# A change to a kernel

A Trainium2 kernel in raw Bass. Each change is traced through the code before it is run; then its result is given, and at the end why.

## The inputs

From the reference program:

~~~python
D_MODEL = 1024
BATCH = 1
SEQ = 256
DEPTH = 1
POOL_WINDOWS = (2, 4, 8, 16)
POOL_GROUPS = 4
POOL_GROUP_DIM = 128
POOL_WIDTH = POOL_GROUPS * POOL_GROUP_DIM
SB_HEADS = 8
SB_HEAD_DIM = 64
SB_WIDTH = SB_HEADS * SB_HEAD_DIM
Q_BLOCK = 128
IN_COLS = POOL_WIDTH + 3 * SB_WIDTH + 2 * D_MODEL
N_EXPERTS = 32
TOP_K = 4
D_EXPERT = D_MODEL
SWIGLU_LIMIT = 7.0
SWIGLU_ALPHA = 1.702
EXPERT_BLOCK = 256
EPS = 1e-6
kernel_name = "hybrid_pool_stickbreaking_moe_block"
_drawn_inputs = setup_inputs
def setup_inputs(seed: int = 0) -> dict:
    key = jax.random.key(seed)
    ks = jax.random.split(key, 20)
    f32 = jnp.float32
    nrm = lambda k, shape, fan_in: jax.random.normal(k, shape, f32) * (fan_in ** -0.5)
    L = DEPTH
    return {
        "x": jax.random.normal(ks[0], (BATCH, SEQ, D_MODEL), f32),
        "norm1_g": 1.0 + 0.05 * jax.random.normal(ks[1], (L, D_MODEL), f32),
        "w_in": nrm(ks[2], (L, D_MODEL, IN_COLS), D_MODEL),
        "q_norm_g": 1.0 + 0.05 * jax.random.normal(ks[3], (L, SB_HEAD_DIM), f32),
        "k_norm_g": 1.0 + 0.05 * jax.random.normal(ks[4], (L, SB_HEAD_DIM), f32),
        "w_pool_grp": nrm(ks[5], (L, POOL_GROUPS, POOL_GROUP_DIM, POOL_GROUP_DIM), POOL_GROUP_DIM),
        "pool_scale": 1.0 + 0.1 * jax.random.normal(ks[6], (L, POOL_WIDTH), f32),
        "w_pool_up": nrm(ks[7], (L, POOL_WIDTH, D_MODEL), POOL_WIDTH),
        "w_attn_up": nrm(ks[8], (L, SB_WIDTH, D_MODEL), SB_WIDTH),
        "w_out": nrm(ks[9], (L, D_MODEL, D_MODEL), D_MODEL),
        "norm2_g": 1.0 + 0.05 * jax.random.normal(ks[10], (L, D_MODEL), f32),
        "w_router": nrm(ks[11], (L, D_MODEL, N_EXPERTS), D_MODEL),
        "b_router": 0.01 * jax.random.normal(ks[12], (L, N_EXPERTS), f32),
        "w_gate_up": nrm(ks[13], (L, N_EXPERTS, D_MODEL, 2 * D_EXPERT), D_MODEL),
        "b_gate_up": 0.01 * jax.random.normal(ks[14], (L, N_EXPERTS, 2 * D_EXPERT), f32),
        "w_down": nrm(ks[15], (L, N_EXPERTS, D_EXPERT, D_MODEL), D_EXPERT),
        "b_down": 0.01 * jax.random.normal(ks[16], (L, N_EXPERTS, D_MODEL), f32),
    }
def setup_inputs(seed=0):
    import zlib
    import numpy as np
    out = dict(_drawn_inputs(seed))
    spreads = {}
    factors = {'b_router': 3.474, 'b_gate_up': 8.0, 'b_down': 8.0, 'q_norm_g': 3.04}
    for name, (base, spread) in spreads.items():
        noise = np.random.default_rng([zlib.crc32(name.encode()), seed]).standard_normal(out[name].shape)
        drawn = base * np.exp(spread * noise) if base else spread * noise
        out[name] = __import__('jax').numpy.asarray(drawn.astype(out[name].dtype))
    for name, factor in factors.items():
        out[name] = (out[name] * factor).astype(out[name].dtype)
    return out
~~~

## The kernel

This version passes the check below. Parts that the changes do not touch are left out, as marked.

~~~python
from contextlib import ExitStack
import concourse.bass as bass
from concourse import mybir
P = 128
ALU = mybir.AluOpType
ACT = mybir.ActivationFunctionType
F32 = mybir.dt.float32
F32R = mybir.dt.float32r
BF16 = mybir.dt.bfloat16
I32 = mybir.dt.int32
U32 = mybir.dt.uint32
AX_X = mybir.AxisListType.X
WINDOWS = (2, 4, 8, 16)
TOP_K = 4
# ... lines 15 to 17 left out
FAR = 1000.0
MASKED = -1.0e30
def hybrid_block_kernel(nc, x, norm1_g, w_in, q_norm_g, k_norm_g, w_pool_grp, pool_scale, w_pool_up,
                        w_attn_up, w_out, norm2_g, w_router, b_router, w_gate_up, b_gate_up, w_down,
                        b_down, out):
    D = x.shape[2]
    S = x.shape[1]
    T = S // P
    KD = D // P
    E = w_router.shape[2]
    HD = q_norm_g.shape[1]
    HEADS = w_attn_up.shape[1] // HD
    PAIRS = HEADS // 2
    G = len(WINDOWS)
    BLK = 512
    FH = D // 2
    SLOTS = 64
    MAX_OVER = S * TOP_K // SLOTS
    ITEMS = E + MAX_OVER
    COLS = ITEMS + 2
# ... lines 38 to 40 left out
    PAD = max(WINDOWS)
# ... lines 42 to 46 left out
    with ExitStack() as ctx:
        def sb(name, shape, dt=F32):
            return ctx.enter_context(nc.sbuf_tensor(name, shape, dt))
        def sem(name):
            return ctx.enter_context(nc.semaphore(name))
        ring_at = (nc.sbuf_base + 31) // 32 * 32
# ... lines 53 to 58 stand in the diff
        bias_up = sb("bias_up", [3 * E, 2 * D], BF16)
        bias_down = sb("bias_down", [3 * E, D], BF16)
        ident = sb("ident", [P, P])
        iota64 = sb("iota64", [P, SLOTS])
        ones_bf = sb("ones_bf", [P, P], BF16)
        below_bf = sb("below_bf", [P, P], BF16)
# ... lines 65 to 68 left out
        tiny = sb("tiny", [P, 48])
        pos_item = sb("pos_item", [P, T, COLS])
        gate_item = sb("gate_item", [P, T, COLS])
        item_sel = sb("item_sel", [3 * E, COLS], BF16)
        sel_item = sb("sel_item", [3 * E, 2, SLOTS], BF16)
# ... lines 74 to 87 left out
        NRAW, NHI, BW = 5, 2, KD * BLK
        HW = BW // 2
        HI_AT, PR_AT = 6, 5
# ... lines 91 to 95 left out
        mix_in = nc.alloc_sbuf_tensor_at("mix_in", [P, 2, 2, PAIRS, S], F32R, offset=ring_at + PR_AT * BW * 4)
        act_in = nc.alloc_sbuf_tensor_at("act_in", [P, 2, KD, S], F32R, offset=scratch_at)
        w_hi_f = [w[:].bitcast(F32) for w in w_hi]
        mix_f = mix_in[:].rearrange("p a b c n -> p (a b) (c n)").bitcast(F32)
        scratch = down_ring[:].rearrange("p a b c -> p (a b c)")
        x_sb = carve(area_x, 0, T, D)
        out_sb = gate_ring[:, 4:8, FH:2 * FH]
        act_f = act_in[:].rearrange("p a k n -> p a (k n)").bitcast(F32)
        hT = carve(scratch, 0, KD, S)
        kT = carve(scratch, 4096, PAIRS, S)
        x1 = carve(scratch, 4096, T, D)
# ... lines 107 to 112 stand in the diff
        mid_down = carve(scratch, 7168, D, dt=BF16)[0:E]
        rest = carve(scratch, 2048, T, D)
        UW = PAD + S
        uT = carve(area_m, 0, G, UW)
# ... lines 117 to 120 left out
        sumA = carve(area_m, 1088, G, UW)
        sumB = carve(area_m, 2176, G, UW)
# ... lines 123 to 129 left out
        from_key = carve(area_m, 6848, P)
        minus = carve(area_m, 6976, P)
        ident_bf = carve(area_m, 7104, P, dt=BF16)
        mask_bf = carve(area_m, 7168, P, dt=BF16)
        inv_count = carve(area_m, 7232, G, PAD)
        parts = carve(area_m, 0, T, 3 * D, dt=BF16)
# ... lines 136 to 141 left out
        r_top = carve(area_m, 5824, T, 8)
        r_idx = carve(area_m, 5840, T, 8, dt=U32)
        r_idf = carve(area_m, 5856, T, 8)
        r_p = carve(area_m, 5872, T, 8)
        r_s = carve(area_m, 5888, 8)
        r_eq = carve(area_m, 5896, T * TOP_K, E)
        r_eqp = carve(area_m, 6152, T * TOP_K, E)
        r_sel = carve(area_m, 6408, T, E, dt=BF16)
        r_pos = carve(area_m, 6440, T, E)
        r_iota = carve(area_m, 6504, E)
# ... lines 152 to 171 left out
        bank = [ctx.enter_context(nc.psum_tensor(f"bank{i}", [P, 512], F32)) for i in range(8)]
        acc, (glu_b, lin_b, y_b, t_b) = bank[0:4], bank[4:8]
# ... lines 174 to 182 left out
        s_const = sem("constants_done")
        s_pool = sem("pool_order")
        s_dve, s_dve2 = sem("dve_order"), sem("dve_loop_order")
        s_act = sem("act_order")
        s_sumsq, s_mean, s_rstd = sem("sumsq_done"), sem("mean_done"), sem("rstd_done")
        s_xT, s_hTh, s_hT = sem("x_transposed"), sem("xT_hi"), sem("xT_ready")
        s_block0, s_diag, s_spread, s_spreadv = ([sem(f"first_block_loaded{c}") for c in range(1 + KD // 2)],
                                                 sem("rstd_on_diagonal"), sem("rstd_spread"), sem("rstd_rows_ready"))
        s_rows, s_cols = sem("rows_transposed"), sem("cols_ready")
# ... lines 192 to 198 stand in the diff
        s_hnT, s_hT2, s_hT3 = sem("x1_transposed"), sem("router_in_by_dve"), sem("router_in_by_act")
        s_back, s_sum = sem("x1_back_in_sum"), sem("moe_sum_done")
# ... lines 201 to 203 left out
        s_soft, s_softe = sem("softmax_in"), sem("softmax_exp")
        s_sel, s_cnt = sem("selection_ready"), sem("ranks_done")
        s_p1, s_rest = sem("part_cast"), sem("rest_ready")
        s_parts, s_parts_b = sem("third_part_of_first_tile"), sem("third_part_of_second_tile")
        s_tab, s_tabv = sem("table_matmuls"), sem("table_steps")
        s_cast, s_left, s_bready = sem("bias_part_cast"), sem("bias_rest_left"), sem("biases_split")
        s_oTT, s_gates = sem("by_expert_ready"), sem("gates_ready")
        s_table, s_ids = sem("pairs_counted"), sem("experts_listed")
        s_sela, s_selb = sem("selector_a_ready"), sem("selector_b_ready")
# ... lines 213 to 217 left out
        s_sr, s_glu, s_sig = sem("swiglu_read"), sem("glu_ready"), sem("sigmoid_ready")
# ... lines 219 to 260 left out
        def head_bank(h):
            return 2 * (h // 2 % 3) + h % 2
# ... lines 263 to 267 left out
        def _(sp):
# ... lines 269 to 339 left out
            for b in (10, 11):
                for h in range(2):
                    if b == 11 and h == 0:
                        sp.wait_ge(s_bready, 1)
# ... lines 344 to 347 left out
            sp.wait_ge(s_lg, T)
            load_down(0, 0)
# ... lines 350 to 356 stand in the diff
                load_gate_rows(2, SLOT[0][j], j)
            for half in range(2):
# ... lines 359 to 409 left out
        def _(pool):
            order = [0]
            def link(ins):
                order[0] += 1
                ins.then_inc(s_pool, 1)
                pool.wait_ge(s_pool, order[0])
# ... lines 416 to 446 left out
            power(tiny[:, 4:6], tiny[:, 2:4], T).then_inc(s_rstd, 1)
# ... lines 448 to 454 left out
            power(tiny[:, 4:5], tiny[:, 2:3], 1).then_inc(s_rstd, 1)
            pool.wait_ge(s_rstd, 4)
            pool.wait_ge(s_wo, 2 * T)
            pool.wait_ge(s_bready, 1)
# ... lines 459 to 466 left out
            power(tiny[:, 5:6], tiny[:, 3:4], 1).then_inc(s_rstd, 1)
            pool.wait_ge(s_rstd, 5)
            pool.wait_ge(s_p1, T + 1)
            QW = D // 4
            for q in range(4):
                nc.gpsimd.tensor_tensor(parts[:, 0, 2 * D + q * QW:2 * D + (q + 1) * QW],
                                        rest[:, 0, q * QW:(q + 1) * QW],
                                        parts[:, 0, D + q * QW:D + (q + 1) * QW], ALU.subtract).then_inc(s_parts, 1)
            pool.wait_ge(s_parts, 4)
        N_CONST = 16
        @block.scalar
        def _(act):
            act.dma_start(rows[ROW_G1:ROW_G1 + KD, :], norm1_g[0].rearrange("(k p) -> k p", p=P)).then_inc(s_g1, 16)
            for r, src in ((ROW_G2, norm2_g), (ROW_PS, pool_scale)):
                n = src.shape[1] // P
                act.dma_start(rows[r:r + n, :], src[0].rearrange("(k p) -> k p", p=P)).then_inc(s_rw, 16)
# ... lines 483 to 488 stand in the diff
                    if b >= NHI:
                        act.wait_ge(*used(b - NHI, h))
# ... lines 491 to 496 left out
            for n in range(1 + KD // 2):
                if n >= 2:
                    split(0, slice(n, n + 1))
                for k in range(KD)[FIRST_CHUNKS[n]]:
# ... lines 501 to 504 left out
                    nc.scalar.activation(act_in[:, 0, k, :], xT_of(k), ACT.Copy,
                                         scale=cols[:, ROW_G1 + k:ROW_G1 + k + 1]).then_inc(s_hTh, 1)
                if n < 2:
                    split(0, slice(n, n + 1))
                if n >= 3:
                    t = n - 3
                    act.wait_ge(s_x[t], 16)
                    nc.scalar.activation(carve(scratch, 4096, T, D)[:, t], x_sb[:, t],
                                         ACT.Square, accum_out=tiny[:, t:t + 1]).then_inc(s_sumsq, 1)
            split(1)
            for n in range(2):
                for t in range(T):
# ... lines 517 to 519 left out
                    nc.scalar.activation(squares[:, t], bank[PROJ[n] + t][:], ACT.Square).then_inc(s_sumsq, 1)
                split(2 + n)
            act.wait_ge(s_rstd, 1)
            for t in range(T):
                act.wait_ge(s_proj, 5 + t)
                nc.scalar.activation(vn[:, t], bank[PROJ[2] + t][:], ACT.Copy, scale=tiny[:, 4 + t:5 + t]) \
# ... lines 526 to 531 stand in the diff
                        if h >= 2:
                            act.wait_ge(s_o, h - 1)
# ... lines 534 to 555 stand in the diff
                                         ACT.Sigmoid).then_inc(s_sigp, 1)
                if n in HI_OF:
                    split(*HI_OF[n])
                if n == 9:
                    act.wait_ge(s_bias, 32)
                    nc.scalar.activation(bias_down[0:E, :], stage_down, ACT.Copy).then_inc(s_cast, 1)
                if n == 11:
                    nc.scalar.activation(bias_up[0:E, :], stage_up, ACT.Copy).then_inc(s_cast, 1)
                if n == 17:
                    act.wait_ge(s_left, 1)
                    nc.scalar.activation(mid_down, stage_down, ACT.Copy).then_inc(s_cast, 1)
                if name == "mix":
                    act.wait_ge(s_unit, n + 1)
                    act.wait_ge(s_cols2, 1)
                    for g in (2 * j, 2 * j + 1):
                        nc.scalar.activation(mix_in[:, 0, 0, g, :], bank[6 + n % 2][:, (g % 2) * S:(g % 2 + 1) * S],
                                             ACT.Copy, scale=cols[:, ROW_PS + g:ROW_PS + g + 1]).then_inc(s_half, 1)
# ... lines 573 to 581 left out
            nc.scalar.activation(mid_up, stage_up, ACT.Copy).then_inc(s_cast, 1)
# ... lines 583 to 588 left out
            last.then_inc(s_bready, 1)
            for t in range(T):
# ... lines 591 to 595 left out
                for k in range(KD // 2, KD):
                    nc.scalar.activation(hT[:, k, t * P:(t + 1) * P], bank[5 + 2 * t][:, (k % 4) * P:(k % 4 + 1) * P],
                                         ACT.Copy, scale=cols[:, ROW_G2 + k:ROW_G2 + k + 1]).then_inc(s_hT3, 1)
# ... lines 599 to 607 stand in the diff
            act.wait_ge(s_soft, 1)
            nc.scalar.activation(r_p, r_p, ACT.Exp).then_inc(s_softe, 1)
            def pair(i):
                for half in range(2):
                    act.wait_ge(s_glu, 2 * i + (half + 1))
                    nc.scalar.activation(sig, glu, ACT.Sigmoid, scale=ALPHA).then_inc(s_sig, 1)
# ... lines 614 to 624 left out
            nc.scalar.activation(o_T, t_b[0:E, :].rearrange("p (a n) -> p a n", n=P), ACT.Copy).then_inc(s_oTT, 1)
            act.wait_ge(s_glu, 1)
            nc.scalar.activation(sig, glu, ACT.Sigmoid, scale=ALPHA).then_inc(s_sig, 1)
            act.wait_ge(s_ptp, 1)
            nc.scalar.activation(place_T.rearrange("p a b -> p (a b)"), y_b[:, 0:T * P], ACT.Copy).then_inc(s_pt, 1)
            act.wait_ge(s_glu, 2)
            nc.scalar.activation(sig, glu, ACT.Sigmoid, scale=ALPHA).then_inc(s_sig, 1)
# ... lines 632 to 643 left out
            nc.scalar.activation(sig, glu, ACT.Sigmoid, scale=ALPHA).then_inc(s_sig, 1)
# ... lines 645 to 650 left out
            nc.scalar.activation(sig, glu, ACT.Sigmoid, scale=ALPHA).then_inc(s_sig, 1)
# ... lines 652 to 659 left out
        def _(dve):
            order = [0]
            def link(ins):
                order[0] += 1
                ins.then_inc(s_dve, 1)
                dve.wait_ge(s_dve, order[0])
            def tt(o, a, b, op):
                return nc.vector.tensor_tensor(o, a, b, op)
# ... lines 668 to 684 left out
            for n in range(1 + KD // 2):
                if n >= 2:
                    split(0, slice(n, n + 1))
                for k in range(KD)[FIRST_CHUNKS[n]]:
                    dve.wait_ge(s_hTh, k + 1 if k < 2 else k // 2 * 2 + 2)
                    nc.vector.scalar_tensor_tensor(out=act_in[:, 1, k, :], in0=xT_of(k),
                                                   scalar=cols[:, ROW_G1 + k:ROW_G1 + k + 1],
                                                   in1=act_f[:, 0, k * S:(k + 1) * S], op0=ALU.mult,
                                                   op1=ALU.subtract).then_inc(s_hT, 1)
# ... lines 694 to 706 left out
            for n, dst in enumerate((qn, kn)):
# ... lines 708 to 716 left out
                if n == 0:
                    dve.wait_ge(s_spread, 1)
                    nc.vector.tensor_copy(cols[:, KD:NROWS], bank[1][:, S + KD:S + NROWS]).then_inc(s_cols2, 1)
                    nc.vector.tensor_scalar(rstd_rows, bank[1][:, 0:S], -1.0, None, ALU.mult).then_inc(s_spreadv, 1)
# ... lines 721 to 729 left out
            for b in range(2):
                dve.wait_ge(s_tr, 1)
                nc.vector.tensor_scalar(qT[:, 2 * b:2 * b + 2, :], bank[TR[0] + b][:].rearrange("p (a n) -> p a n", n=S),
                                        cols[:, ROW_Q:ROW_Q + 1], float(HD) ** -0.5, ALU.mult, ALU.mult) \
                    .then_inc(s_qk, 1)
            split(3, ONE)
            dve.wait_ge(s_tr, 2)
            for b in range(2):
# ... lines 738 to 748 stand in the diff
                tt(act_in[:, 1, 2 * j:2 * j + 2, :], gate_p[:, 2 * j:2 * j + 2, :],
# ... lines 750 to 755 stand in the diff
                        if h >= 2:
# ... lines 757 to 769 stand in the diff
                    dve.wait_ge(s_unit, n + 1)
                    if j == 0:
                        dve.wait_ge(s_spreadv, 1)
                    tt(uT[:, 2 * j:2 * j + 2, PAD:], both, scale, ALU.mult).then_inc(s_ev, 1)
                    if j == 1:
                        dve.wait_ge(s_ev, n + 1)
                        src = uT
                        for level in range(G):
                            dst = (sumA, sumB)[level % 2]
                            step = 1 << level
# ... lines 780 to 792 stand in the diff
                    tt(gate_p[:, k:k + 2, :], both, scale, ALU.mult).then_inc(s_ev, 1)
                elif name == "mix":
# ... lines 795 to 800 left out
                elif name == "pool_up":
# ... lines 802 to 804 left out
                    tt(v, both, v, ALU.mult).then_inc(s_ev, 1)
                elif name.startswith("ga"):
                    dve.wait_ge(s_unit, n + 1)
                    k = 4 * int(name[2]) + 2 * j
                    tt(gate_a[:, k:k + 2, :], both, scale, ALU.mult).then_inc(s_ev, 1)
# ... lines 810 to 813 left out
                if name == "attn_up":
# ... lines 815 to 817 left out
                    tt(v, both, v, ALU.mult).then_inc(s_ev, 1)
                    dve.wait_ge(s_ev, n + 1)
                    tt(m, m, v, ALU.add).then_inc(s_mf, 1)
# ... lines 821 to 834 left out
            def mean_square(t):
                dve.wait_ge(s_sumsq, 7 + t)
                mean(3 + t, (tiny[:, 2 + t:3 + t], tiny[:, t:t + 1]), D)
            def router_in(t):
                dve.wait_ge(s_hnT, t + 1)
# ... lines 840 to 850 stand in the diff
                link(nc.vector.scalar_tensor_tensor(out=r_lg[:, t], in0=bank[4 + 2 * t][:, 0:E],
                                                    scalar=tiny[:, 4 + t:5 + t], in1=router_b[:], op0=ALU.mult,
# ... lines 853 to 883 stand in the diff
                tt(place_bf.rearrange("p t (j s) -> p t j s", s=SLOTS),
                   iota64[:].unsqueeze(1).unsqueeze(1).to_broadcast([P, T, 2, SLOTS]),
                   pos_item[:, :, at].unsqueeze(3).to_broadcast([P, T, 2, SLOTS]), ALU.is_equal).then_inc(s_onehot, 1)
            def gated(at):
# ... lines 888 to 906 stand in the diff
            dve.wait_ge(s_softe, 1)
            link(nc.vector.tensor_reduce(r_s[:, 0:T], r_p[:, :, 0:TOP_K], AX_X, ALU.add))
            link(nc.vector.reciprocal(r_s[:, 0:T], r_s[:, 0:T]))
# ... lines 910 to 1016 left out
            for half in range(2):
# ... lines 1018 to 1021 left out
                nc.vector.tensor_scalar(glu, glu_b[:], LIMIT, None, ALU.min).then_inc(s_glu, 1)
                nc.vector.tensor_scalar(lin, lin_b[:], LIMIT, -LIMIT, ALU.min, ALU.max).then_inc(s_sr, 1)
                dve.wait_ge(s_glu, n1)
                dve.wait_ge(s_sr, n1 + 1)
# ... lines 1026 to 1029 left out
                tt(lin, lin, sig, ALU.mult).then_inc(s_actr, 1)
# ... lines 1031 to 1037 left out
        def _(pe):
            def mm(o, lhsT, rhs, start):
                return nc.tensor.matmul(o, lhsT, rhs, start=start, stop=True, skip_group_check=True)
# ... lines 1041 to 1046 stand in the diff
                pe.wait_ge(s_x[t], 16)
                for k in range(KD):
                    last = nc.tensor.transpose(xT_of(k)[:, t * P:(t + 1) * P], x_sb[:, t, k * P:(k + 1) * P], ident[:])
                    if t == T - 1 and (k == 0 or k % 2):
                        last.then_inc(s_xT, 1)
                if t == 0:
                    pe.wait_ge(s_g1, 16)
                    nc.tensor.transpose(bank[4][:, 0:KD], rows[0:KD], ident[0:KD, 0:KD]).then_inc(s_rows, 1)
# ... lines 1055 to 1059 left out
            def weights(b, h, at, n):
                at = 2 * at + h * n if b == 0 else at + h * HW
# ... lines 1062 to 1101 left out
            def transposed(src, b, count):
                pe.wait_ge(s_qkn, count)
# ... lines 1104 to 1111 left out
            pe.wait_ge(s_const, 5)
            pe.wait_ge(s_rw, 16 * 4)
            mm(bank[1][:, 0:S], minus, rstd_diag, True)
            nc.tensor.transpose(bank[1][:, S:S + NROWS], rows[0:NROWS], ident[0:NROWS, 0:NROWS]).then_inc(s_spread, 1)
            project(1, bank[PROJ[1]:PROJ[1] + T], no_wait, s_proj)
            pe.wait_ge(s_spreadv, 1)
            transposed(qn, TR[0], T)
# ... lines 1119 to 1127 stand in the diff
                        for half in range(2):
                            h = 2 * (t - 2) + half
                            o = bank[head_bank(h)][half * HD:(half + 1) * HD, :]
                            last = mm(o[:, key * P:S], vn[:, key, h * HD:(h + 1) * HD],
# ... lines 1132 to 1143 stand in the diff
                    heads = [(bank[head_bank(2 * t + half)], slice(half * HD, (half + 1) * HD)) for half in range(2)]
                    for o, r in heads:
                        mm(o[:, 0:S], kT[r, t, 0:P], qT[r, t, :], True)
                    for o, r in heads:
                        mm(o[:, S:S + P], kT[r, t, P:S], qT[r, t, P:S], False)
# ... lines 1149 to 1154 stand in the diff
                for half in range(2):
                    dst = o[:, half * S:(half + 1) * S]
                    if name == "mix":
                        if n == 4 and half == 0:
                            pe.wait_ge(s_dT, 1)
# ... lines 1160 to 1163 left out
                    if name in ("pool_up", "attn_up"):
                        which = name == "attn_up"
                        if j == 0 and half == 0:
                            pe.wait_ge(s_oT, HEADS) if which else unit_wait(pe, 5)
# ... lines 1168 to 1205 left out
                        x1_transposed(0)
                last.then_inc(s_wo, 1)
            router(0, range(0, KD // 2))
# ... lines 1209 to 1243 stand in the diff
                for t in range(T):
                    nc.tensor.transpose(t_b[0:E, t * P:(t + 1) * P], r_pos[:, t], ident[:])
                    last = nc.tensor.transpose(t_b[0:E, (T + t) * P:(T + t + 1) * P], gate_item[:, t, 0:E], ident[:])
# ... lines 1247 to 1252 left out
            def blocks_before():
                pe.wait_ge(s_tabv, 1)
                mm(y_b[0:1, 128:129], o_neg[:, 0:1], o_cnt[:, 0:1], False)
                mm(y_b[0:E, 64:64 + MAX_OVER], below_bf[0:E, 0:E], o_cbf, False).then_inc(s_tab, 1)
            def over_items():
# ... lines 1258 to 1265 left out
                mm(y_b[0:1, 192:192 + MAX_OVER], o_neg[:, 0:1], o_sel[:, 1], False).then_inc(s_tab, 1)
# ... lines 1267 to 1270 left out
            def gate_up(i, half, ks, after={}, first=False):
                for k in ks:
# ... lines 1273 to 1280 left out
                    for b, m in ((glu_b, 0), (lin_b, 1)):
                        for c in range(2):
                            lo = m * D + c * FH
                            last = mm(b[c * SLOTS:(c + 1) * SLOTS, :], hT_items[:, k, half * SLOTS:(half + 1) * SLOTS],
                                      gate_ring[:, s, lo:lo + FH], False)
# ... lines 1286 to 1295 stand in the diff
                    lo = c // 2 * 2 * P
                    last = nc.tensor.transpose(t_b[:, c * P:(c + 1) * P], lin[:, lo + c % 2:lo + 2 * P:2], ident[:])
                last.then_inc(s_aps, 1)
            def down(to, src, weight, ks):
# ... lines 1300 to 1307 left out
            def pair(i):
                for half in range(2):
                    n0 = 2 * i + half
                    slots = slice(half * SLOTS, (half + 1) * SLOTS)
                    if half == 0:
                        pe.wait_ge(s_sela, i + 1)
                    else:
                        pe.wait_ge(s_selb, i + 1)
                    pe.wait_ge(s_sr, n0 + 1)
# ... lines 1317 to 1373 left out
            def first_odd(k):
                if k == 0:
                    pe.wait_ge(s_early, 16 * (NDOWN // 2))
# ... lines 1377 to 1386 stand in the diff
            bias(glu_b, 1, bias_up, 0)
            bias(lin_b, 1, bias_up, D)
# ... lines 1389 to 1404 left out
            pe.wait_ge(s_sr, 3)
# ... lines 1406 to 1488 left out
~~~

## The check

Each version is built for the chip and then run in the instruction-level simulator with its race detector on. The run must end, and the outputs must be finite and agree with the reference within bounds. A version can fail by a data race, a semaphore race, a deadlock, NaN or inf, wrong values, a read of memory that it has not written, or a refusal by the build. The simulator fills memory that was never written with NaN and refuses most reads of bytes that still belong to an earlier tile.

## Change 1, to the kernel above

~~~diff
--- before.py
+++ after.py
@@ -53,6 +53,7 @@
         gate_ring = sb("gate_ring", [P, NSLOT, 2 * D])
         scratch_at = (nc.sbuf_base + 31) // 32 * 32
         down_ring = sb("down_ring", [P, NDOWN, 2, D])
+        early_at = (nc.sbuf_base + 31) // 32 * 32
         early_down = sb("early_down", [P, NDOWN // 2, 2, D])
         area_x = sb("area_x", [P, 2 * D])
         area_m = sb("area_m", [P, 7360])
@@ -107,6 +108,10 @@
         squares = carve(scratch, 6144, 2, BLK)
         soft = carve(scratch, 6144, 2, 384)
         spos = carve(scratch, 6912, 2, 384)
+        sp_hi = nc.alloc_sbuf_tensor_at("sp_hi", [P, 2, 384], F32R, offset=early_at)
+        sp_lo = nc.alloc_sbuf_tensor_at("sp_lo", [P, 2, 384], F32R, offset=early_at + 768 * 4)
+        from_key_r = nc.alloc_sbuf_tensor_at("from_key_r", [P, P], F32R, offset=early_at + 1536 * 4)
+        sp_hi_f = sp_hi[:].bitcast(F32)
         rstd_rows = carve(scratch, 7680, S)
         rstd_diag = carve(scratch, 7936, S)
         stage_down = carve(scratch, 6144, D)[0:E]
@@ -192,7 +197,8 @@
         s_proj, s_first = sem("projected"), sem("first_half_projected")
         s_qkn, s_vn, s_tr, s_qk = sem("qk_normed"), sem("v_ready"), sem("qk_transposed"), sem("qk_ready")
         s_dT = sem("pool_diff_ready")
-        s_z, s_ln, s_sp = sem("scores_done"), sem("ln_done"), sem("softplus_done")
+        s_z, s_ln, s_sp = sem("scores_done"), sem("ln_done"), sem("softplus_parts")
+        s_spf = sem("softplus_steps")
         s_acc, s_prob, s_o = sem("logprob_done"), sem("prob_done"), sem("attn_done")
         s_oh, s_oT, s_mrg = sem("attnT_hi"), sem("attnT_ready"), sem("merged_ready")
         s_wo, s_x1 = sem("out_proj_done"), sem("x1_ready")
@@ -350,7 +356,7 @@
             sp.wait_ge(s_back, 2 * T)
             load_down(0, 2)
             sp.wait_ge(s_parts, 4)
-            sp.wait_ge(s_parts_b, 1)
+            sp.wait_ge(s_parts_b, 2)
             load_down(0, 1)
             for j in range(2):
                 sp.wait_ge(s_gu, j + 1)
@@ -483,6 +489,8 @@
             for r, src in ((ROW_Q, q_norm_g), (ROW_K, k_norm_g)):
                 act.dma_start(rows[r:r + 1, :].rearrange("o (h d) -> o h d", d=HD),
                               src.unsqueeze(1).to_broadcast([1, 2, HD])).then_inc(s_rw, 16)
+            act.wait_ge(s_const, 1)
+            nc.scalar.activation(tiny[:, 10:11], ident[:, 0:1], ACT.Copy)
             def split(b, which=slice(0, None)):
                 for lo, n, number in pieces(b)[which]:
                     h = lo // HW
@@ -526,6 +534,20 @@
                     .then_inc(s_vn, 1)
             for n, (name, j) in enumerate(UNITS):
                 t = STEP.get(n, -1)
+                if 0 <= t - 2 < PAIRS:
+                    for h in (2 * (t - 2), 2 * (t - 2) + 1):
+                        act.wait_ge(s_o, h + 1)
+                        r = slice(h % 2 * HD, (h % 2 + 1) * HD)
+                        nc.scalar.activation(mix_in[r, 1, 0, h // 2, :], bank[head_bank(h)][r, 0:S], ACT.Copy) \
+                            .then_inc(s_oh, 1)
+                if 0 <= t < PAIRS:
+                    for h in (2 * t, 2 * t + 1):
+                        act.wait_ge(s_z, h + 1)
+                        if h >= 2:
+                            act.wait_ge(s_spf, 2 * (h - 2) + 1)
+                        nc.scalar.activation(soft[:, h % 2], bank[head_bank(h)][:, 0:384], ACT.Abs).then_inc(s_act, 1)
+                        act.wait_ge(s_act, 2 * h + 1)
+                        nc.scalar.activation(soft[:, h % 2], soft[:, h % 2], ACT.Exp, scale=-1.0).then_inc(s_act, 1)
                 if 0 <= t - 1 < PAIRS:
                     for h in (2 * (t - 1), 2 * (t - 1) + 1):
                         act.wait_ge(s_acc, h + 1)
@@ -534,22 +556,10 @@
                         nc.scalar.activation(attn_prob[:, h % 2], bank[head_bank(h)][:, 0:384], ACT.Exp) \
                             .then_inc(s_prob, 1)
                 if 0 <= t < PAIRS:
-                    for h in (2 * t, 2 * t + 1):
-                        act.wait_ge(s_z, h + 1)
-                        if h >= 2:
-                            act.wait_ge(s_sp, h - 1)
-                        nc.scalar.activation(soft[:, h % 2], bank[head_bank(h)][:, 0:384], ACT.Abs).then_inc(s_act, 1)
-                        act.wait_ge(s_act, 2 * h + 1)
-                        nc.scalar.activation(soft[:, h % 2], soft[:, h % 2], ACT.Exp, scale=-1.0).then_inc(s_act, 1)
                     act.wait_ge(s_act, 4 * t + 4)
                     for h in (2 * t, 2 * t + 1):
                         nc.scalar.activation(soft[:, h % 2], soft[:, h % 2], ACT.Ln, bias=1.0).then_inc(s_ln, 1)
-                if 0 <= t - 2 < PAIRS:
-                    for h in (2 * (t - 2), 2 * (t - 2) + 1):
-                        act.wait_ge(s_o, h + 1)
-                        r = slice(h % 2 * HD, (h % 2 + 1) * HD)
-                        nc.scalar.activation(mix_in[r, 1, 0, h // 2, :], bank[head_bank(h)][r, 0:S], ACT.Copy) \
-                            .then_inc(s_oh, 1)
+                    nc.scalar.activation(tiny[:, 11:12], ident[:, 0:1], ACT.Exp)
                 if n == 8:
                     act.wait_ge(s_ev, 8)
                     nc.scalar.activation(gate_p.rearrange("p a b -> p (a b)"), gate_p.rearrange("p a b -> p (a b)"),
@@ -599,9 +609,12 @@
                 act.wait_ge(s_rstd, 4 + t)
                 nc.scalar.activation(parts[:, t, 0:D], x1[:, t], ACT.Copy, scale=tiny[:, 4 + t:5 + t]) \
                     .then_inc(s_p1, 1)
-            for t in range(T):
-                act.wait_ge(s_rest, t + 1)
-                nc.scalar.activation(parts[:, t, D:2 * D], rest[:, t], ACT.Copy).then_inc(s_p1, 1)
+            act.wait_ge(s_rest, 2)
+            nc.scalar.activation(parts[:, 0, D:2 * D], rest[:, 0], ACT.Copy).then_inc(s_p1, 1)
+            for n in range(2):
+                act.wait_ge(s_rest, 3 + n)
+                nc.scalar.activation(parts[:, 1, D + n * FH:D + (n + 1) * FH], rest[:, 1, n * FH:(n + 1) * FH],
+                                     ACT.Copy).then_inc(s_p1, 1)
             for t in range(T):
                 for n in range(2):
                     nc.scalar.activation(acc[2 * t + n][:], x1[:, t, n * FH:(n + 1) * FH], ACT.Copy).then_inc(s_back, 1)
@@ -738,11 +751,21 @@
                 nc.vector.tensor_scalar(kT[:, 2 * b:2 * b + 2, :], bank[TR[1] + b][:].rearrange("p (a n) -> p a n", n=S),
                                         cols[:, ROW_K:ROW_K + 1], None, ALU.mult).then_inc(s_qk, 1)
             split(3, TWO)
+            dve.wait_ge(s_const, 4)
+            link(nc.vector.tensor_copy(from_key_r[:], from_key))
             for v in (uT, sumA, sumB):
                 link(nc.vector.memset(v[:, :, 0:PAD], 0.0))
             def bias_rest(count, stage, part):
                 dve.wait_ge(s_cast, count)
                 tt(stage, stage, part, ALU.subtract).then_inc(s_left, 1)
+            def window_means():
+                for g, w in enumerate(WINDOWS):
+                    s = (sumA, sumB)[g % 2][:, g]
+                    link(tt(s[:, 0:PAD], s[:, PAD:2 * PAD], inv_count[:, g, :], ALU.mult))
+                    nc.vector.scalar_tensor_tensor(out=uT[:, g, 2 * PAD:], in0=s[:, 2 * PAD:], scalar=1.0 / w,
+                                                   in1=uT[:, g, 2 * PAD:], op0=ALU.mult, op1=ALU.subtract)
+                    link(tt(uT[:, g, PAD:2 * PAD], s[:, 0:PAD], uT[:, g, PAD:2 * PAD], ALU.subtract))
+                nc.vector.memset(tiny[:, 7:8], 0.0).then_inc(s_dT, 1)
             def merged_rest(j):
                 dve.wait_ge(s_mhi, j + 1)
                 dve.wait_ge(s_mf, j + 1)
@@ -750,6 +773,12 @@
                    carve(act_f[:, 0, :], 2 * j * S, 2, S), ALU.subtract).then_inc(s_mrg, 1)
             for n, (name, j) in enumerate(UNITS):
                 t = STEP.get(n, -1)
+                if 0 <= t - 2 < PAIRS:
+                    for h in (2 * (t - 2), 2 * (t - 2) + 1):
+                        dve.wait_ge(s_oh, h + 1)
+                        r = slice(h % 2 * HD, (h % 2 + 1) * HD)
+                        tt(mix_in[r, 1, 1, h // 2, :], bank[head_bank(h)][r, 0:S],
+                           mix_f[r, 2, h // 2 * S:(h // 2 + 1) * S], ALU.subtract).then_inc(s_oT, 1)
                 if 0 <= t < PAIRS:
                     for h in (2 * t, 2 * t + 1):
                         dve.wait_ge(s_ln, h + 1)
@@ -757,13 +786,13 @@
                             dve.wait_ge(s_acc, h - 1)
                         nc.vector.scalar_tensor_tensor(out=spos[:, h % 2], in0=bank[head_bank(h)][:, 0:384],
                                                        scalar=0.0, in1=soft[:, h % 2], op0=ALU.max,
-                                                       op1=ALU.add).then_inc(s_sp, 1)
-                if 0 <= t - 2 < PAIRS:
-                    for h in (2 * (t - 2), 2 * (t - 2) + 1):
-                        dve.wait_ge(s_oh, h + 1)
-                        r = slice(h % 2 * HD, (h % 2 + 1) * HD)
-                        tt(mix_in[r, 1, 1, h // 2, :], bank[head_bank(h)][r, 0:S],
-                           mix_f[r, 2, h // 2 * S:(h // 2 + 1) * S], ALU.subtract).then_inc(s_oT, 1)
+                                                       op1=ALU.add).then_inc(s_spf, 1)
+                        dve.wait_ge(s_spf, 2 * h + 1)
+                        nc.vector.tensor_copy(sp_hi[:, h % 2], spos[:, h % 2]).then_inc(s_spf, 1)
+                        dve.wait_ge(s_spf, 2 * h + 2)
+                        tt(sp_lo[:, h % 2], spos[:, h % 2], sp_hi_f[:, h % 2], ALU.subtract).then_inc(s_sp, 1)
+                if n == 2:
+                    window_means()
                 both = bank[6 + n % 2][:].rearrange("p (a n) -> p a n", n=S)
                 scale = rstd_rows.unsqueeze(1).to_broadcast([P, 2, S])
                 if name == "u":
@@ -780,13 +809,6 @@
                             link(tt(dst[:, level:, PAD:], src[:, level:, PAD:], src[:, level:, PAD - step:UW - step],
                                     ALU.add))
                             src = dst
-                        for g, w in enumerate(WINDOWS):
-                            s = (sumA, sumB)[g % 2][:, g]
-                            link(tt(s[:, 0:PAD], s[:, PAD:2 * PAD], inv_count[:, g, :], ALU.mult))
-                            nc.vector.scalar_tensor_tensor(out=uT[:, g, 2 * PAD:], in0=s[:, 2 * PAD:], scalar=1.0 / w,
-                                                           in1=uT[:, g, 2 * PAD:], op0=ALU.mult, op1=ALU.subtract)
-                            link(tt(uT[:, g, PAD:2 * PAD], s[:, 0:PAD], uT[:, g, PAD:2 * PAD], ALU.subtract))
-                        nc.vector.memset(tiny[:, 7:8], 0.0).then_inc(s_dT, 1)
                 elif name.startswith("gp"):
                     dve.wait_ge(s_unit, n + 1)
                     k = 4 * int(name[2]) + 2 * j
@@ -840,11 +862,14 @@
                 tt(hT[:, 0:KD // 2, t * P:(t + 1) * P], bank[4 + 2 * t][:].rearrange("p (a n) -> p a n", n=P),
                    cols[:, ROW_G2:ROW_G2 + KD // 2].unsqueeze(2).to_broadcast([P, KD // 2, P]), ALU.mult) \
                     .then_inc(s_hT2, 1)
-            def remainder(t):
-                dve.wait_ge(s_p1, t + 1)
-                nc.vector.scalar_tensor_tensor(out=rest[:, t], in0=x1[:, t], scalar=tiny[:, 4 + t:5 + t],
-                                               in1=parts[:, t, 0:D], op0=ALU.mult, op1=ALU.subtract) \
+            def remainder(t, n):
+                cut = slice(n * FH, (n + 1) * FH)
+                nc.vector.scalar_tensor_tensor(out=rest[:, t, cut], in0=x1[:, t, cut], scalar=tiny[:, 4 + t:5 + t],
+                                               in1=parts[:, t, cut], op0=ALU.mult, op1=ALU.subtract) \
                     .then_inc(s_rest, 1)
+            def third_part(t, n):
+                tt(parts[:, t, 2 * D + n * FH:2 * D + (n + 1) * FH], rest[:, t, n * FH:(n + 1) * FH],
+                   parts[:, t, D + n * FH:D + (n + 1) * FH], ALU.subtract).then_inc(s_parts_b, 1)
             def top(t):
                 dve.wait_ge(s_lg, t + 1)
                 dve.wait_ge(s_rstd, 4 + t)
@@ -853,31 +878,45 @@
                                                     op1=ALU.add))
                 link(nc.vector.max(r_top[:, t], r_lg[:, t]))
                 link(nc.vector.max_index(r_idx[:, t], r_top[:, t], r_lg[:, t]))
+            eq4 = r_eq.rearrange("p (t r) e -> p t r e", r=TOP_K)
+            eqp4 = r_eqp.rearrange("p (t r) e -> p t r e", r=TOP_K)
+            def chosen(t):
+                dve.wait_ge(s_const, N_CONST)
+                link(tt(eq4[:, t], r_iota.unsqueeze(1).to_broadcast([P, TOP_K, E]),
+                        r_idx[:, t, 0:TOP_K].unsqueeze(2).to_broadcast([P, TOP_K, E]), ALU.is_equal))
+                with nc.allow_low_precision(reason="sums of four zeros and ones, at most one of them a one"):
+                    nc.vector.tensor_reduce(r_sel[:, t], eq4[:, t].rearrange("p r e -> p e r"), AX_X, ALU.add) \
+                        .then_inc(s_sel, 1)
+            def selector(half, col, signal):
+                nc.vector.tensor_copy(sel_item[:, half, :], item_sel[:, col].to_broadcast([3 * E, SLOTS])) \
+                    .then_inc(signal, 1)
+            dve.wait_ge(s_const, 11)
+            selector(0, slice(0, 1), s_sela)
+            selector(1, slice(1, 2), s_selb)
+            nc.vector.memset(pos_item[:, :, ITEMS:], -FAR)
+            nc.vector.memset(gate_item[:, :, ITEMS:], 0.0)
             add_x(0, 0)
             add_x(0, 1)
             add_x(1, 0).then_inc(s_x1, 1)
             mean_square(0)
             router_in(0)
             add_x(1, 1).then_inc(s_x1, 1)
-            remainder(0)
+            dve.wait_ge(s_p1, 1)
+            remainder(0, 0)
+            remainder(0, 1)
             mean_square(1)
             router_in(1)
             top(0)
-            remainder(1)
+            chosen(0)
+            nc.vector.memset(tiny[:, 7:8], 0.0).then_inc(s_sr, 1)
+            dve.wait_ge(s_p1, 2)
+            remainder(1, 0)
             top(1)
-            dve.wait_ge(s_const, N_CONST)
-            eq4 = r_eq.rearrange("p (t r) e -> p t r e", r=TOP_K)
-            eqp4 = r_eqp.rearrange("p (t r) e -> p t r e", r=TOP_K)
-            link(tt(eq4, r_iota.unsqueeze(1).unsqueeze(1).to_broadcast([P, T, TOP_K, E]),
-                    r_idx[:, :, 0:TOP_K].unsqueeze(3).to_broadcast([P, T, TOP_K, E]), ALU.is_equal))
-            with nc.allow_low_precision(reason="sums of four zeros and ones, at most one of them a one"):
-                nc.vector.tensor_reduce(r_sel, eq4.rearrange("p t r e -> p t e r"), AX_X, ALU.add).then_inc(s_sel, 1)
-            tt(r_p, r_top, r_top[:, :, 0:1].to_broadcast([P, T, 8]), ALU.subtract).then_inc(s_soft, 1)
-            nc.vector.memset(pos_item[:, :, ITEMS:], -FAR)
-            nc.vector.memset(gate_item[:, :, ITEMS:], 0.0)
-            dve.wait_ge(s_sel, 1)
+            chosen(1)
+            remainder(1, 1)
+            dve.wait_ge(s_sel, T)
             dve.wait_ge(s_cnt, 1)
-            link(nc.vector.scalar_tensor_tensor(out=r_pos, in0=lin_b[:, 0:T * E].rearrange("p (t e) -> p t e", e=E),
+            link(nc.vector.scalar_tensor_tensor(out=r_pos, in0=t_b[:, 0:T * E].rearrange("p (t e) -> p t e", e=E),
                                                 scalar=FAR, in1=r_sel, op0=ALU.add, op1=ALU.mult))
             link(nc.vector.tensor_scalar(pos_item[:, :, 0:E], r_pos, FAR, None, ALU.subtract))
             def places(at):
@@ -888,19 +927,16 @@
                 tt(place_g.rearrange("p t (j s) -> p t j s", s=SLOTS),
                    place_bf.rearrange("p t (j s) -> p t j s", s=SLOTS),
                    gate_item[:, :, at].unsqueeze(3).to_broadcast([P, T, 2, SLOTS]), ALU.mult).then_inc(s_place, 1)
-            def selector(half, col, signal):
-                nc.vector.tensor_copy(sel_item[:, half, :], item_sel[:, col].to_broadcast([3 * E, SLOTS])) \
-                    .then_inc(signal, 1)
             def evacuate_gather(r, banks=(t_b, y_b)):
                 src = banks[r][:].rearrange("p (a n) -> p a n", n=P)
                 g = pair_gain[:, 4 * r:4 * r + 4].unsqueeze(2).to_broadcast([P, 4, P])
                 tt(hT_items[:, 4 * r:4 * r + 4, :], src, g, ALU.mult).then_inc(s_gev, 1)
             places(slice(0, 2))
-            nc.vector.memset(tiny[:, 7:8], 0.0).then_inc(s_sr, 1)
-            dve.wait_ge(s_p1, 2 * T)
-            tt(parts[:, 1, 2 * D:3 * D], rest[:, 1], parts[:, 1, D:2 * D], ALU.subtract).then_inc(s_parts_b, 1)
-            selector(0, slice(0, 1), s_sela)
-            selector(1, slice(1, 2), s_selb)
+            dve.wait_ge(s_p1, 4)
+            third_part(1, 0)
+            dve.wait_ge(s_p1, 5)
+            third_part(1, 1)
+            tt(r_p, r_top, r_top[:, :, 0:1].to_broadcast([P, T, 8]), ALU.subtract).then_inc(s_soft, 1)
             dve.wait_ge(s_gps, 1)
             dve.wait_ge(s_g2, 16)
             evacuate_gather(0)
@@ -1041,6 +1077,9 @@
             def run_idle(to, count):
                 for _ in range(count):
                     mm(to[:, 0:P], ident[:], ident[:], True)
+            def run_beside(count):
+                for _ in range(count):
+                    mm(t_b[:, P:2 * P], ident[:], ident[:], False)
             pe.wait_ge(s_const, 1)
             run_idle(bank[7], 6)
             for t in range(T):
@@ -1119,9 +1158,10 @@
             project(2, bank[PROJ[2]:PROJ[2] + T], no_wait, s_proj, lambda: transposed(kn, TR[1], 2 * T))
             pe.wait_ge(s_const, 7)
             pe.wait_ge(s_qk, 4)
-            pe.wait_ge(s_vn, T)
             for n, (name, j) in enumerate(UNITS):
                 t = STEP.get(n, -1)
+                if t == 2:
+                    pe.wait_ge(s_vn, T)
                 if 0 <= t - 2 < PAIRS:
                     pe.wait_ge(s_prob, 2 * (t - 2) + 2)
                     for key in range(T):
@@ -1132,12 +1172,6 @@
                                       attn_prob[:, half, key * S:(key + 1) * S - key * P], key == 0)
                             if key == T - 1:
                                 last.then_inc(s_o, 1)
-                if 0 <= t - 1 < PAIRS:
-                    for h in (2 * (t - 1), 2 * (t - 1) + 1):
-                        pe.wait_ge(s_sp, h + 1)
-                        o, s = bank[head_bank(h)], spos[:, h % 2]
-                        mm(o[:, 0:S + P], from_key, s, False)
-                        mm(o[:, P:S], minus, s[:, S:S + P], False).then_inc(s_acc, 1)
                 if 0 <= t < PAIRS:
                     if t >= 3:
                         pe.wait_ge(s_oT, 2 * (t - 3) + 2)
@@ -1149,6 +1183,13 @@
                     for o, r in heads:
                         mm(o[:, 0:P], ident_bf, mask_bf, False)
                         mm(o[:, S:S + P], ident_bf, mask_bf, False).then_inc(s_z, 1)
+                if 0 <= t - 1 < PAIRS:
+                    for h in (2 * (t - 1), 2 * (t - 1) + 1):
+                        pe.wait_ge(s_sp, h + 1)
+                        o = bank[head_bank(h)]
+                        mm(o[:, 0:S + P], from_key_r[:], sp_hi[:, h % 2], False)
+                        mm(o[:, 0:S + P], from_key_r[:], sp_lo[:, h % 2], False)
+                        mm(o[:, P:S], minus, spos[:, h % 2, S:S + P], False).then_inc(s_acc, 1)
                 if n >= 2:
                     unit_wait(pe, n - 2)
                 o = bank[6 + n % 2]
@@ -1209,35 +1250,50 @@
             x1_transposed(1)
             router(0, range(KD // 2, KD))
             router(1, range(KD))
-            run_idle(t_b, 5)
             pe.wait_ge(s_sel, 1)
-            pe.wait_ge(s_const, N_CONST)
-            mm(lin_b[:, 0:E], below_bf[:], r_sel[:, 0], True)
-            mm(lin_b[:, E:2 * E], ones_bf[:], r_sel[:, 0], False)
-            mm(lin_b[:, E:2 * E], below_bf[:], r_sel[:, 1], False).then_inc(s_cnt, 1)
+            mm(t_b[:, 0:E], below_bf[:], r_sel[:, 0], True)
+            mm(t_b[:, E:2 * E], ones_bf[:], r_sel[:, 0], False)
+            def bias(to, half, table, at):
+                for c in range(2):
+                    mm(to[c * SLOTS:(c + 1) * SLOTS, :], sel_item[:, half, :], table[:, at + c * FH:at + (c + 1) * FH],
+                       True)
+            pe.wait_ge(s_bready, 1)
+            pe.wait_ge(s_sela, 1)
+            pe.wait_ge(s_sr, 1)
+            bias(glu_b, 0, bias_up, 0)
+            bias(lin_b, 0, bias_up, D)
+            run_beside(2)
+            pe.wait_ge(s_sel, T)
+            mm(t_b[:, E:2 * E], below_bf[:], r_sel[:, 1], False).then_inc(s_cnt, 1)
             def gather(r, third=None, banks=(t_b, y_b)):
                 o = banks[r]
                 first = True
                 for t in range(T):
                     for part in range(3):
-                        if third and part == 2:
-                            third(t)
+                        if third:
+                            third(r, t, part)
                         for k in range(4 * r, 4 * r + 4):
                             lo = part * D + k // 2 * 2 * P
                             last = mm(o[:, (k % 4) * P:(k % 4 + 1) * P],
                                       parts[:, t, lo + k % 2:lo + 2 * P:2], place_bf[:, t, :], first)
                             first = False
                 last.then_inc(s_gps, 1)
-            def third_part(t):
-                if t == 0:
-                    pe.wait_ge(s_parts, 4)
-                else:
-                    pe.wait_ge(s_parts_b, 1)
-            run_idle(t_b, 3)
+            def part_there(r, t, part):
+                if r == 0:
+                    if t == 0 and part == 0:
+                        pe.wait_ge(s_p1, 3)
+                    if t == 0 and part == 2:
+                        pe.wait_ge(s_parts, 4)
+                    if t == 1 and part == 1:
+                        pe.wait_ge(s_p1, 4)
+                if t == 1 and r == 1 and part == 1:
+                    pe.wait_ge(s_p1, 5)
+                if t == 1 and part == 2:
+                    pe.wait_ge(s_parts_b, r + 1)
+            run_beside(3)
             pe.wait_ge(s_onehot, 1)
-            pe.wait_ge(s_p1, 2 * T)
-            gather(0, third_part)
-            gather(1)
+            gather(0, part_there)
+            gather(1, part_there)
             def by_expert():
                 pe.wait_ge(s_gev, 1)
                 pe.wait_ge(s_gates, 1)
@@ -1286,10 +1342,6 @@
                     last.then_inc(s_gu, 1)
                     if k in after:
                         after[k]()
-            def bias(to, half, table, at):
-                for c in range(2):
-                    mm(to[c * SLOTS:(c + 1) * SLOTS, :], sel_item[:, half, :], table[:, at + c * FH:at + (c + 1) * FH],
-                       True)
             def act_transposed(n1):
                 pe.wait_ge(s_actr, n1)
                 for c in range(FH // P):
@@ -1377,10 +1429,6 @@
                 if k >= NDOWN and k % 2 == 0:
                     pe.wait_ge(s_dl[k // 2], 32)
                 return early_down if k < NDOWN else down_ring
-            pe.wait_ge(s_sela, 1)
-            pe.wait_ge(s_sr, 1)
-            bias(glu_b, 0, bias_up, 0)
-            bias(lin_b, 0, bias_up, D)
             gate_up(0, 0, range(KD), {2: by_expert, 4: expert_counts, 5: blocks_before, 7: over_items}, first=True)
             pe.wait_ge(s_selb, 1)
             pe.wait_ge(s_sr, 2)
~~~

### Trace

1. Hunks in the diff's order.
 - `early_at`, `sp_hi`, `sp_lo`, `from_key_r`: new F32R names over the first 6656 bytes of `early_down`.
 - `s_sp` now counts finished high/low pairs, and `s_spf` is new. sp waits `s_parts_b` 2.
 - ACT: early dummy into `tiny[:, 10:11]`; step order becomes attention copy, Abs/Exp(t), probability(t-1), Ln(t), dummy into `tiny[:, 11:12]`. `s_p1` now ends at 5.
 - DVE: `from_key_r` copy; `window_means` at n == 2; attention rest first; softplus split.
 - DVE, MoE: half-tile `remainder` and `third_part`, per-tile `chosen`, early selectors and memsets, ranks read from `t_b`.
 - PE: `run_beside`; `s_vn` wait moved to t == 2; scores before log-probabilities; F32R matmuls; ranks in `t_b`; early `bias`; per-part gather waits.

2. Aliases. `early_down` holds `NDOWN // 2` times 8192 bytes. The new names take 768*4 + 768*4 + 128*4 = 6656 bytes, inside it, so nothing grows. Is its DMA issued only after the last `s_acc`? The issuing lines are left out, and the printed lines do not settle it.

3. Operands. `mm(o[:, 0:S + P], from_key_r[:], sp_hi[:, h % 2], False)` has F32R on both sides and 384 fp32 columns, within one bank. `sp_hi` is written by `tensor_copy(sp_hi[:, h % 2], spos[:, h % 2])`, `sp_lo` by the subtraction carrying `s_sp`, and `from_key_r` by a linked copy far earlier on DVE. PE waits `s_sp, h + 1`. For the source of `from_key_r`, DVE waits `s_const, 4` and has already passed `s_spread`, which follows PE's wait for 5. The number of the `from_key` constant itself is left out.

4. Softplus counts. Head 0: the sum brings `s_spf` to 1, DVE waits 1, the copy brings 2, DVE waits 2, and the subtraction brings `s_sp` to 1. Head 3: 7, 8, then `s_sp` 4. Head 7: 15, 16, then 8. ACT's Abs(h) waits 2*(h-2)+1: for h = 2 that is 1, when head 0's read of `soft[:, 0]` is done. `sp_hi[:, h % 2]` is rewritten after `s_acc, h - 1`; the increment sits on the last of head h-2's three matmuls, and matmuls complete in program order. Closed.

5. Can the new step order form a cycle? At t = 0, scores(0) lead to Abs, Exp and Ln(0), then `s_sp` 1 and 2. At t = 1 PE issues scores(1) and then log-probabilities(0), which need `s_sp` 2 from DVE step 0. ACT does Abs/Exp(1), probability(0) and Ln(1); DVE does softplus(1) after `s_acc` 1 and 2. At t = 3 scores(3) wait `s_oT` 2, which DVE gives at step 2 after ACT's `s_oh` 2 and PE's `s_o` 2, both at step 2. At t = 5 only the output part of pair 3 remains. Every wait looks to an earlier step or to an earlier part of the same step. No cycle.

6. `window_means` at n == 2. Its inputs `sumA` and `sumB` come from linked adds at n == 1. PE reads behind `pe.wait_ge(s_dT, 1)` under `n == 4`. Nothing PE does for units 2 or 3 waits `s_dT`. Closed.

7. `s_vn` moved. `vn` is first read at t == 2, where the wait now stands. The old wait also kept PE off the banks that ACT reads through `bank[PROJ[2] + t]`. Scores(0) write banks 0 and 1, scores(1) banks 2 and 3, and unit 0 bank 6. With `PROJ[2]` equal to 4 nothing is lost; with 2 or 6 a read could be overwritten. The value is left out, so this remains open.

8. Early DVE work. `dve.wait_ge(s_const, 11)` stands before `mean_square(0)`, which Pool needs to reach its fourth `s_rstd`. The numbers of Pool's constants are left out; the step is safe if the first eleven precede that wait. Pool's wait `s_p1, T + 1` = 3 still means tile 0's second part.

9. Half-tile counts. `s_rest` runs 1, 2 (tile 0), 3, 4 (tile 1); ACT waits 2, 3, 4. `s_p1` runs 1, 2, 3, 4, 5. The gather waits 3 first, 4 before tile 1's part 1 at r = 0, and 5 at r = 1; `s_parts_b` 1 and 2 match the two `third_part` halves. Chunks 0 to 3 use columns 0 to 511 and 4 to 7 use 512 to 1023, as the `FH` cuts do. Closed.

10. Banks 4 and 5 taken earlier by `bias`. `s_sr` 1 now follows `top(0)`, whose linked read of `bank[4]` is complete. ACT's read of `bank[5]` raises `s_hT3`, ahead of the router work. `top(1)` reads bank 6, which `bias` does not touch. `bias_up` is behind `s_bready`, and `sel_item[:, 0]` behind `s_sela`. Closed on the printed lines.

11. Ranks in bank 7. `acc, (glu_b, lin_b, y_b, t_b) = bank[0:4], bank[4:8]` makes `t_b` bank 7. PE writes `t_b[:, 0:E]` and `t_b[:, E:2 * E]`, then `run_beside(2)` writes columns 128 to 255. With `start=False` the partial ranks in columns 32 to 63 keep their bits. The last rank matmul raises `s_cnt`. DVE reads only after that, so the first two idle matmuls precede the read.

12. What does PE do after `s_cnt`? Between definitions of functions, the next issued instructions are `run_beside(3)`, and only then `pe.wait_ge(s_onehot, 1)`. Each is `mm(t_b[:, P:2 * P], ident[:], ident[:], False)`: a write to bank 7 on all 128 partitions. On DVE, `dve.wait_ge(s_cnt, 1)` releases `in0=t_b[:, 0:T * E]`, a read of bank 7 on all 128 partitions. Nothing holds the three matmuls until that read ends; `s_onehot` comes later, from `places`.

13. Do disjoint columns save it? The bytes differ: columns 0 to 63 against 128 to 255. The Trainium skill's PSUM page says that two engines on the same bank and 32-partition quadrant at once collide even at disjoint columns, that the hardware does not arbitrate, and that colliding readers mostly get wrong data. The old code read ranks from `lin_b` (bank 5) while `run_idle(t_b, 3)` ran in bank 7, so the conflict is new. Timing favours an overlap, because both sides are released by the same `s_cnt` matmul and PE has no wait at all.

14. Does a later wait order them? `gather(0)` begins with a start on bank 7 behind `s_onehot`, which follows the linked `r_pos`; that pair is safe. The three idle matmuls alone are unordered with the read.

15. Weighing. Attention counts, part counts and bank reuse for `bias` close. The alias on `early_down` and the `s_vn` move rest on lines left out, and either would fail as an unordered access too. The printed fault is `run_beside(3)` writing bank 7 while DVE reads the ranks there, unordered on every schedule. The forecast is a PSUM bank conflict between PE and DVE, reported as a data race.

Verdict before the run: it fails with a data race (chance of passing: 22 in 100).

### Result

The version failed with a data race.

~~~text
PsumBankConflict: PSUM bank conflict (core 0): DVE READ(bank7) and the earlier PE WRITE(bank7) both use PSUM bank 7, partitions 0-31, and nothing orders them: the earlier instruction is PE instruction #1316 and engine DVE is only synchronized with PE instructions through #1313.
Prior Instruction I-3177 :  PE Matmult out=[dt.float32@bank7_set+128:[[512, 128], [1, 128]]] in=[dt.float32@ident_set:[[128, 128], [1, 128]], dt.float32@ident_set:[[128, 128], [1, 128]]] start_tensor_calc=False stop_tensor_calc=True tile_size=(128, 128) tile_position=(0, 0) 
Current Instruction I-1536 : DVE TensorScalarPtr wait:S[ranks_done]>=1 out=[dt.float32@area_m_set+6440:[[7360, 128], [1, 64]]] in=[dt.float32@bank7_set:[[512, 128], [1, 64]], 1000, dt.bfloat16@area_m_set+12816:[[14720, 128], [1, 64]]] op0=AluOpType.add reverse0=False op1=AluOpType.mult reverse1=False apply_transpose=False is_tensor_scalar_addr=False is_scalar_tensor_tensor=True is_tensor_tensor_scan=False negate_second_output=False  update:S[dve_order]++1
~~~

## Trying a fix

Step 12 found it: PE #1314 to #1316 are the three matmuls of `run_beside(3)`, I-3177 the last; DVE's I-1536, released by `ranks_done`, knows PE only through #1313. They need another bank: `y_b`, bank 6, is idle until `gather(1)`.

~~~diff
--- before.py
+++ after.py
@@ -1291,5 +1291,5 @@
                 if t == 1 and part == 2:
                     pe.wait_ge(s_parts_b, r + 1)
-            run_beside(3)
+            run_idle(y_b, 3)
             pe.wait_ge(s_onehot, 1)
             gather(0, part_there)
~~~

Bank 7 gets no PE write between `s_cnt` and `s_onehot`, which follows the linked rank read. Bank 6's logits are read in `top(1)` before `s_sel` reaches `T`, which PE has awaited; `gather(1)` later starts that bank afresh. No count or allocation changes. A left-out reader of bank 6, or a later fault among the constants or part counts, remains the risk; passing is likely. Chance of passing: 84 in 100.

The patched version passed the check.

The pass shows that with the three idle matmuls in bank 6 the check finds no fault; the patched version was not run on a chip. The patch cures the fault. It adds no wait and takes back no other part of the change: three idle matmuls with the same operands still run ahead of the `s_onehot` wait, now with a start in bank 6. The printed lines show no second place to mend.

## Why change 1 failed

The deciding rule is on the Trainium skill's PSUM page: two engines in one bank and 32-partition quadrant at once collide even at disjoint columns, raising an error and mostly spoiling the read. Before the change, the ranks lay in bank 5 and the idle matmuls in bank 7, so no order was needed. A run on a chip would be harmed when the two accesses overlap in time.

The trace in hindsight. The forecast was right. Steps 11 to 13 decided it and hold: step 12 found the missing wait, step 13 supplied the bank rule, and step 11 correctly cleared `run_beside(2)`.

Steps 2, 3, 7 and 8 rested on left-out lines: the early loads of `early_down`, the constant numbers and `PROJ[2]`. Step 6 also assumes where the `u` units fall in `UNITS`. Step 10 calls itself closed on the printed lines, but no PE wait for `s_hT3` is printed; the printed order for bank 5 runs through `s_p1` 1, which ACT raises after that read and DVE awaits before `chosen(0)`. The patched version keeps the alias and the moved `s_vn` wait, so those doubts close for the simulator only. "Timing favours an overlap" in step 13 is a guess that the result does not measure.

To carry over. When a PSUM result or filler matmuls move to another bank, check by bank and 32-partition quadrant that no matmul issued after the result's signal writes that bank in the reader's quadrants before the reader is known to be done; disjoint columns do not separate them.
